# A change to a kernel

A Trainium2 kernel in Tile. Each change is traced through the code before it is run; then its result is given, and at the end why.

## The inputs

From the reference program:

~~~python
D_MODEL = 1024
BATCH = 1
SEQ = 512
DEPTH = 2
N_MIXERS = 2
N_NSA_LAYERS = (DEPTH + 1) // 2
N_HGRN_LAYERS = DEPTH // 2
NSA_HEADS = 16
NSA_KV_GROUPS = 4
NSA_GROUP_SIZE = NSA_HEADS // NSA_KV_GROUPS
NSA_HEAD_DIM = D_MODEL // NSA_HEADS
NSA_Q_DIM = NSA_HEADS * NSA_HEAD_DIM
NSA_KV_DIM = NSA_KV_GROUPS * NSA_HEAD_DIM
NSA_IN_DIM = NSA_Q_DIM + 6 * NSA_KV_DIM + 3 * NSA_HEADS
CMP_BLOCK = 32
CMP_STRIDE = 16
SEL_BLOCK = 64
N_SELECT = 8
WINDOW = 512
Q_BLOCK = 32
FORCED_SCORE = 1.0e4
REL_BUCKETS = 32
REL_MAX_DISTANCE = 1024
HGRN_EXPAND = 128
HGRN_HEADS = D_MODEL // HGRN_EXPAND
HGRN_KEY_DIM = HGRN_EXPAND
HGRN_VALUE_DIM = D_MODEL // HGRN_HEADS
HGRN_F_DIM = HGRN_HEADS * HGRN_KEY_DIM
HGRN_IN_DIM = 2 * HGRN_F_DIM + 2 * D_MODEL
HGRN_CHUNK = 32
MOE_GROUPS = 4
MOE_EXPERTS_PER_GROUP = 4
MOE_EXPERTS = MOE_GROUPS * MOE_EXPERTS_PER_GROUP
MOE_TOP_K = 2
MOE_FF = 512
MOE_ROW_BLOCK = 128
NORM_EPS = 1e-6
kernel_name = 'hybrid_nsa_hgrn2_hier_moe_adaln'
def setup_inputs(seed: int = 0) -> dict:
    key = jax.random.key(seed)
    ks = jax.random.split(key, 24)
    f32 = jnp.float32
    D = D_MODEL
    def nrm(k, shape, s):
        return jax.random.normal(k, shape, f32) * s
    return {
        'x': nrm(ks[0], (BATCH, SEQ, D), 1.0),
        'c': nrm(ks[1], (BATCH, D), 1.0),
        'ada_w': nrm(ks[2], (DEPTH, 2, D, 3 * D), 0.5 * D ** -0.5),
        'ada_b': nrm(ks[3], (DEPTH, 2, 3 * D), 0.01),
        'norm_g': 1.0 + nrm(ks[4], (DEPTH, 2, D), 0.01),
        'rel_bias': nrm(ks[5], (REL_BUCKETS, NSA_HEADS), 0.5),
        'nsa_w_in': nrm(ks[6], (N_NSA_LAYERS, D, NSA_IN_DIM), D ** -0.5),
        'nsa_q_gain': 1.0 + nrm(ks[7], (N_NSA_LAYERS, NSA_HEAD_DIM), 0.01),
        'nsa_k_gain': 1.0 + nrm(ks[8], (N_NSA_LAYERS, 3, NSA_HEAD_DIM), 0.01),
        'nsa_cmp_pe': nrm(ks[9], (N_NSA_LAYERS, 2, CMP_BLOCK, NSA_HEAD_DIM), 0.02),
        'nsa_cmp_w1': nrm(ks[10], (N_NSA_LAYERS, 2, CMP_BLOCK * NSA_HEAD_DIM, NSA_HEAD_DIM),
                          (CMP_BLOCK * NSA_HEAD_DIM) ** -0.5),
        'nsa_cmp_w2': nrm(ks[11], (N_NSA_LAYERS, 2, NSA_HEAD_DIM, NSA_HEAD_DIM), NSA_HEAD_DIM ** -0.5),
        'nsa_w_out': nrm(ks[12], (N_NSA_LAYERS, NSA_Q_DIM, D), NSA_Q_DIM ** -0.5),
        'hgrn_w_in': nrm(ks[13], (N_HGRN_LAYERS, D, HGRN_IN_DIM), D ** -0.5),
        'hgrn_lower_bounds': 1.0 + nrm(ks[14], (DEPTH, HGRN_F_DIM), 0.1),
        'hgrn_out_gain': 1.0 + nrm(ks[15], (N_HGRN_LAYERS, HGRN_VALUE_DIM), 0.01),
        'hgrn_w_out': nrm(ks[16], (N_HGRN_LAYERS, D, D), D ** -0.5),
        'moe_router_group': nrm(ks[17], (DEPTH, D, MOE_GROUPS), D ** -0.5),
        'moe_router_expert': nrm(ks[18], (DEPTH, D, MOE_EXPERTS), D ** -0.5),
        'moe_w1': nrm(ks[19], (DEPTH, MOE_EXPERTS, D, MOE_FF), D ** -0.5),
        'moe_w3': nrm(ks[20], (DEPTH, MOE_EXPERTS, D, MOE_FF), D ** -0.5),
        'moe_w2': nrm(ks[21], (DEPTH, MOE_EXPERTS, MOE_FF, D), MOE_FF ** -0.5),
    }
def setup_inputs(seed=0):
    import zlib
    import numpy as np
    out = dict(_drawn_inputs(seed))
    spreads = {}
    factors = {'ada_b': 3.454,
     'norm_g': 6.011,
     'nsa_q_gain': 8.0,
     'nsa_k_gain': 8.0,
     'nsa_cmp_pe': 8.0,
     'hgrn_lower_bounds': 8.0,
     'hgrn_out_gain': 8.0}
    for name, (base, spread) in spreads.items():
        noise = np.random.default_rng([zlib.crc32(name.encode()), seed]).standard_normal(out[name].shape)
        drawn = base * np.exp(spread * noise) if base else spread * noise
        out[name] = jnp.asarray(drawn.astype(out[name].dtype))
    for name, factor in factors.items():
        out[name] = (out[name] * factor).astype(out[name].dtype)
    return out
~~~

## The kernel

This version passes the check below. Parts that the changes do not touch are left out, as marked.

~~~python
import math
from contextlib import ExitStack
import concourse.bass as bass
import concourse.tile as tile
from concourse import mybir
from concourse.masks import make_identity
from concourse._compat import with_exitstack
F32 = mybir.dt.float32
F32R = mybir.dt.float32r
BF16 = mybir.dt.bfloat16
I32 = mybir.dt.int32
AF = mybir.ActivationFunctionType
ALU = mybir.AluOpType
AX = mybir.AxisListType
T = 512
D = 1024
NT = T // 128
NK = D // 128
# ... lines 19 to 31 left out
PINS = len(PINNED)
BEFORE = 2
HSTREAM = 1.25
HADA = 0.45
HPRIO = 600
MPRIO = 400
# ... lines 38 to 44 stand in the diff
ROWS = 1 + sum(CAPS)
SPILL = 1536
HG_RATIO = 1.3
PBUFS = 6
PSPLIT = 3
AHEAD = 2
LEAD = 44
TOGETHER = 4000
BLOCKS = {128: [(0, 64), (64, 64)], 96: [(0, 64), (64, 32)], 64: [(0, 64)]}
@with_exitstack
def kernel_body(ctx: ExitStack, tc: tile.TileContext, I, out, dbg=None, upto="all"):
    nc = tc.nc
    dbg = dbg or {}
    const = ctx.enter_context(tc.tile_pool(name="const", bufs=1))
    ring = ctx.enter_context(tc.tile_pool(name="ring", bufs=RING))
    small = ctx.enter_context(tc.tile_pool(name="small", bufs=4))
    dram = ctx.enter_context(tc.tile_pool(name="dram", bufs=1, space=bass.MemoryType.DRAM))
    psum = ctx.enter_context(tc.tile_pool(name="psum", bufs=1, space=bass.MemoryType.PSUM))
    def sb(name, side="left", bufs=1):
        return tc.tile_pool(name=name, bufs=bufs, side=side, reuse_waits="tile")
    def mm_ps(name):
        return psum.tile([128, 512], F32, tag="mm", bufs=3, name=name)
    def tp_ps(name):
        return psum.tile([128, 512], F32, tag="tp", bufs=3, name=name)
    def acc_ps(name):
        return psum.tile([128, 512], F32, tag="acc", bufs=2, name=name)
    def dump(name, ap, rows=slice(None)):
        if name in dbg:
            nc.sync.dma_start(out=dbg[name][rows], in_=ap)
    def load_w(src, pool=ring, eng=nc.sync):
        w = pool.tile([128, 8, 512], F32, tag="w", name="w")
        loads.append(eng.dma_start(out=w, in_=src))
# ... lines 77 to 79 left out
    yd = dram.tile([ROWS + SPILL, D], F32, name="yd")
    xnd = dram.tile([T, D], F32, name="xnd")
    ident = const.tile([128, 128], F32, name="ident")
# ... lines 83 to 87 left out
    def cs(name):
        a, n = CST[name]
        return cst[:, a:a + n]
# ... lines 91 to 94 left out
        nc.scalar.activation(dst, src, AF.Exp, scale=-1.0)
        nc.vector.tensor_scalar(dst, dst, 1.0, None, op0=ALU.add)
# ... lines 97 to 114 left out
    def edge(ins, other, sync=False):
        tc.add_manual_dep(ins.ins, other.ins.name,
                          mybir.DependencyInfo(mybir.DependencyClass.Sync if sync else mybir.DependencyClass.NoSync,
                                               mybir.DependencyReason.DATA), reason="side by side")
    def side_by_side(makes):
        first = last = makes[0]()
        for make in makes[1:]:
            with tc.high_priority(offset=TOGETHER):
                ins = make()
            edge(ins, last)
            last = ins
        return first
    mods = {}
# ... lines 128 to 130 left out
    def ada_parts(l, s):
        aw = I["ada_w"][l, s]
        mod = const.tile([128, 16], F32, name=f"mod{l}{s}")
        gg = const.tile([128, 2, 128], F32, name=f"gg{l}{s}")
        mods[l, s] = mod
# ... lines 136 to 144 left out
        def part(t, w):
# ... lines 146 to 155 left out
            row = small.tile([128, 128], F32, tag="adarow", bufs=2, name="adarow")
# ... lines 157 to 166 left out
    def in_turn(parts, ahead, wpool=ring):
        q = []
        for load, part in parts:
            q.append((part, load(wpool)))
            if len(q) > ahead:
                part, w = q.pop(0)
                yield from part(w)
        for part, w in q:
            yield from part(w)
    def gate_row(gg, t):
        ps = tp_ps("gate_ps")
# ... lines 178 to 189 left out
    def rms_rows(dst, src, n, order=None):
        ss = small.tile([128, 1], F32, tag="ss", name="ss")
        nc.scalar.activation(dst, src, AF.Square, accum_out=ss)
        nc.vector.tensor_scalar(ss, ss, 1.0 / n, EPS, op0=ALU.mult, op1=ALU.add)
        rs = small.tile([128, 1], F32, tag="rs", name="rs")
        normed.append(nc.gpsimd.tensor_tensor(rs, ss, mhalf, op=ALU.pow))
# ... lines 196 to 202 left out
    def norm_T(pool, work, mod, load, before=None):
        hi = pool.tile([128, NK, T], F32R, name="hThi")
        lo = pool.tile([128, NK, T], F32R, name="hTlo")
        xn = work.tile([128, NT, D], F32, name="xn")
        for t in range(NT):
            rms_rows(xn[:, t], load(work, t), D)
        blocks = [(half, k) for half in range(2) for k in range(0, NK, 2)]
        if before:
            blocks = [(half, k) for q in (0, 4) for half in range(2) for k in (q, q + 2)]
        for i, (half, k) in enumerate(blocks):
            if before and i % 4 == 0:
                before(i // 4)
            c = slice(256 * half, 256 * half + 256)
            tp = tp_ps("h_tp")
            for i in range(4):
                j, t = divmod(i, 2)
                nc.tensor.transpose(tp[:, 128 * i:128 * i + 128],
                                    xn[:, 2 * half + t, 128 * (k + j):128 * (k + j) + 128], ident)
            hf = work.tile([128, 2, 256], F32, tag="hf", bufs=3, name="hf")
            for j in range(2):
                a, m = tp[:, 256 * j:256 * j + 256], k + j
                nc.scalar.activation(hi[:, m, c], a, AF.Identity, bias=mod[:, m:m + 1], scale=mod[:, 8 + m:9 + m])
                nc.vector.tensor_scalar(hf[:, j], a, mod[:, 8 + m:9 + m], mod[:, m:m + 1], op0=ALU.mult, op1=ALU.add)
            eng = nc.gpsimd if k % 4 else nc.vector
            eng.tensor_sub(lo[:, k:k + 2, c], hf, hi[:, k:k + 2, c].bitcast(F32))
        return hi, lo
    def run(g):
        for _ in g:
# ... lines 231 to 236 left out
        for _ in main:
# ... lines 238 to 252 left out
    def proj_stream(pool, h, tiles, ws=None, last=None):
# ... lines 254 to 260 left out
        late = None
        for n, (_, pieces) in enumerate(tiles):
            nxt = []
            w = tiles[n + 1][0]() if n + 1 < len(tiles) else None
            for p, (kind, i, done) in enumerate(pieces):
# ... lines 266 to 283 left out
                late = done(ps)
# ... lines 285 to 289 left out
    def out_proj(wp, ot, wts, scale=None):
# ... lines 291 to 310 left out
        pool, gate_b, src, xs, consume = yield
        late = None
        for nh in range(2):
            nxt = []
            cs = slice(512 * nh, 512 * nh + 512)
            for t in range(NT) if nh == 0 else range(NT - 1, -1, -1):
# ... lines 317 to 325 left out
                for k in range(begun, NK):
# ... lines 327 to 329 left out
                    if late and k == LATE:
                        late()
                        late = None
# ... lines 333 to 335 left out
                if nh == 1:
                    late = consume(t, xs[t])
# ... lines 338 to 347 left out
    def nsa_heads(l, load, win, m, st, ada0, fill):
# ... lines 349 to 363 left out
        with sb("first") as wk, sb("adaw", bufs=2) as aw:
            ada0 = [ada0[i] for i in (0, 2, 1, 3)]
            xs = {t: load(wk, t) for t in range(NT)}
            early = [ada0[i][0](p) for i, p in enumerate((ring, aw, aw, ring))]
# ... lines 368 to 431 left out
        def half_tiles(half, qkv, wk):
            kT, V, qT, qhl = qkv
            def kv_done(t, ps):
# ... lines 435 to 437 left out
                def late():
# ... lines 439 to 448 left out
            def q_done(t, ps):
# ... lines 450 to 453 left out
                def late():
# ... lines 455 to 544 left out
        ot = wts = None
        last = []
        for half in range(2):
            with sb("qkv") as qp:
# ... lines 549 to 551 left out
                with sb("proj") as wk:
                    if half == 0:
                        with sb("cmp") as cp:
# ... lines 555 to 562 left out
                            w2 = cp.tile([128, 128], F32, name="cw2")
# ... lines 564 to 592 left out
                    m.otp = m.left.enter_context(sb("ot", side="right"))
                    ot = m.otp.tile([128, 8, T], F32, tag="w", name="ot")
                with sb("attn0") as av, sb("attn") as at:
                    n = (len(fill) + 1) // 2 if half == 0 else len(fill)
                    part = [fill.pop(0) for _ in range(n)]
# ... lines 598 to 601 left out
    def attend(at, av, half, qkv, kcT, vcp, G, tabd, ot, other, todo, last):
        kT, V, qT, _ = qkv
# ... lines 604 to 658 left out
        def scores(pair, br, last=None):
# ... lines 660 to 736 left out
        fronts = [scores(*u, last if u == units[0] else None) for u in units]
# ... lines 738 to 746 left out
        def advance(n):
            nonlocal done
            for _ in range(n - done):
                next(front, None)
            done = max(n, done)
        advance(steps[0])
        for i, u in enumerate(units):
            for k, _ in enumerate(values(*u)):
# ... lines 755 to 758 left out
    def hgrn(l, m0, st0, fill):
        win = I["hgrn_w_in"][0]
        with ExitStack() as st:
            pool = st.enter_context(sb("hgrn"))
            wsp = st.enter_context(sb("hsplit"))
            with sb("hfirst") as wk:
# ... lines 765 to 771 stand in the diff
            outer = ExitStack()
            m = Moe(l, outer.enter_context(sb("moe", side="right")))
            m.begin(nc.scalar)
            m.stack = outer
            m.under, m.x = m0.under, m0.x
            m.otp = m.left.enter_context(sb("hot", side="right"))
            ot = m.otp.tile([128, 8, T], F32, tag="w", name="ot")
# ... lines 779 to 782 left out
            def streamed():
                st.close()
                got.append(out_begin(wst, ot, out_weights(I["hgrn_w_out"][0]), gain))
            with sb("hwork", side="right") as wk:
                hgrn_heads(h, win, m0, ot, wk, wsp, ws0, lbc, fill, streamed)
# ... lines 788 to 793 left out
    def hgrn_load(win, c0, c1, eng=nc.sync):
        w = ring.tile([128, 8, 512], F32, tag="w", name="w")
        for i, c in enumerate((c0, c1)):
            eng.dma_start(out=w[:, :, 256 * i:256 * i + 256],
# ... lines 798 to 803 left out
        tp = tp_ps("lb_ps")
# ... lines 805 to 818 left out
    def hgrn_heads(h, win, m0, ot, wk, wsp, ws0, lbc, fill, streamed):
        parts = [{} for _ in range(4)]
# ... lines 821 to 834 left out
        def vg_done(s, t, ps):
            if t == 0:
                for n in "vg":
                    parts[s][n] = wk.tile([128, NT, 256], F32, tag=n + "S", bufs=2, name=n + "S")
# ... lines 839 to 847 left out
        tiles = []
# ... lines 849 to 890 left out
        for i, _ in enumerate(merge(heads(), ada, HADA)):
# ... lines 892 to 949 left out
    def hgrn_rest(wk, box, d, j, hd, ot):
# ... lines 951 to 984 left out
        on = wk.tile([128, NT, 128], F32, tag="on", bufs=1, name="on")
        po4 = po.rearrange("p (t d) -> p t d", t=NT)
        nc.scalar.activation(on, po4, AF.Square)
        ss = small.tile([128, 8], F32, tag="ss8", name="ss8")
        nc.vector.tensor_reduce(out=ss[:, 0:NT], in_=on, op=ALU.add, axis=AX.X)
        nc.vector.tensor_scalar(ss[:, 0:NT], ss[:, 0:NT], 1.0 / 128, EPS, op0=ALU.mult, op1=ALU.add)
        rs = small.tile([128, 8], F32, tag="rs8", name="rs8")
        nc.gpsimd.tensor_tensor(rs[:, 0:NT], ss[:, 0:NT], mhalf.to_broadcast([128, NT]), op=ALU.pow)
        yield
        yield
        nc.vector.tensor_mul(on, po4, rs[:, 0:NT, None].to_broadcast([128, NT, 128]))
        nc.vector.tensor_mul(on, on, gS[:, :, 128 * j:128 * j + 128])
        yield
        tp = tp_ps("ho_tp")
        for t in range(NT):
            nc.tensor.transpose(tp[:, 128 * t:128 * t + 128], on[:, t], ident)
        nc.scalar.activation(ot[:, hd], tp, AF.Copy)
        yield
    class Moe:
        def __init__(self, l, pool):
# ... lines 1005 to 1007 left out
            self.mod = mods[l, 1]
            self.wr = pool.tile([128, NK, 20], F32, name="wr")
            self.L = pool.tile([128, NT, 20], F32, name="logits")
            self.loaded = []
            self.loads = [(part, p) for p in range(16) for part in range(3)]
            self.in_order, self.last = False, None
        def begin(self, eng):
            l = self.l
# ... lines 1016 to 1027 stand in the diff
            self.brow = self.pool.tile([128, 20], F32, name="brow")
            nc.vector.tensor_copy(self.brow, ps[:, 0:20])
            pp = tp_ps("mp_ps")
            for i in range(4):
                for g in range(4):
                    nc.tensor.matmul(pp[32 * g:32 * g + 32, 4 * i:4 * i + 4], ident[:, i::4], self.mod[:, g::4],
# ... lines 1034 to 1037 left out
        def load(self, n, pool, eng=nc.sync):
            for _ in range(n):
                if not self.loads:
                    return
                part, p = self.loads.pop(0)
                if p >= PINS and part == 0:
# ... lines 1044 to 1046 left out
                e = slice(PINNED[p], PINNED[p] + 1) if p < PINS else bass.ds(self.eid, 1)
                w = pool.tile([128, 8, 512], F32, tag="w", name="w")
                self.load_part(w, part, e, eng)
                self.loaded.append(w)
        def load_part(self, w, part, e, eng):
            if part < 2:
                for i, name in enumerate(("moe_w1", "moe_w3")):
                    eng.dma_start(out=w[:, 4 * i:4 * i + 4].rearrange("p k n -> p (k n)"),
                                  in_=I[name][self.l, e, 512 * part:512 * part + 512]
# ... lines 1056 to 1059 left out
        def tokens(self, t, xs):
            l = self.l
            r = slice(128 * t, 128 * t + 128)
            xn = self.work.tile([128, D], F32, tag="rows", bufs=2, name="xn")
            rs = rms_rows(xn, xs, D, spread)
            self.kept = nc.scalar.dma_start(out=xnd[r], in_=xn)
            def late():
                xt = self.work.tile([128, NK, 128], F32, tag="rowsT", bufs=2, name="xt")
                for j in range(2):
                    tp = tp_ps("xt_tp")
                    for i in range(4):
                        k = 4 * j + i
                        nc.tensor.transpose(tp[:, 128 * i:128 * i + 128], xs[:, 128 * k:128 * k + 128], ident)
# ... lines 1073 to 1075 left out
                    else:
                        nc.scalar.activation(xt[:, 4 * j:4 * j + 4], src, AF.Copy)
                ps = acc_ps("lg_ps")
                for k in range(NK):
                    nc.tensor.matmul(ps[:, 0:20], xt[:, k], self.wra[:, k], start=(k == 0), stop=(k == NK - 1))
                nc.vector.scalar_tensor_tensor(self.L[:, t], ps[:, 0:20], rs, self.brow, op0=ALU.mult, op1=ALU.add)
            return late
        def first_max(self, src, tag):
# ... lines 1084 to 1088 left out
            nc.vector.tensor_tensor(oh, src, m[:, :, None].to_broadcast(b), op=ALU.is_equal)
            nc.vector.tensor_mul(oh, oh, cs("desc")[:, None, :].to_broadcast(b))
            s = pool.tile([128, NT], F32, name="s_" + tag)
            nc.vector.tensor_reduce(out=s, in_=oh, op=ALU.max, axis=AX.X)
            nc.vector.tensor_tensor(oh, oh, s[:, :, None].to_broadcast(b), op=ALU.is_equal)
            return oh, m
        def route(self):
            L = self.L
# ... lines 1097 to 1103 stand in the diff
            with sb("route") as rp:
                self.route_in(rp, L)
        def route_in(self, pool, L):
            self.rp = pool
            lg = L[:, :, 0:4]
            ohg, mg = self.first_max(lg, "g")
            pr = pool.tile([128, NT, 4, 4], F32, name="pr")
            nc.vector.tensor_mul(pr, L[:, :, 4:20].rearrange("p t (g j) -> p t j g", g=4),
                                 ohg[:, :, None, :].to_broadcast([128, NT, 4, 4]))
            le = pool.tile([128, NT, 4], F32, name="le")
            nc.vector.tensor_reduce(out=le.rearrange("p t j -> p (t j)"), in_=pr.rearrange("p t j g -> p (t j) g"),
                                    op=ALU.add, axis=AX.X)
            oh1, m1 = self.first_max(le, "1")
            l2 = pool.tile([128, NT, 4], F32, name="l2")
            nc.vector.scalar_tensor_tensor(l2, oh1, NEG, le, op0=ALU.mult, op1=ALU.add)
            oh2, m2 = self.first_max(l2, "2")
            E = []
            for k, oh in enumerate((oh1, oh2)):
                e = pool.tile([128, NT, 16], F32, name=f"E{k}")
                nc.vector.tensor_mul(e.rearrange("p t (g j) -> p t g j", g=4),
                                     ohg[:, :, :, None].to_broadcast([128, NT, 4, 4]),
                                     oh[:, :, None, :].to_broadcast([128, NT, 4, 4]))
                E.append(e)
# ... lines 1127 to 1144 left out
                nc.vector.tensor_tensor(rh, cs("iota")[:, None, :].to_broadcast([128, NT, 128]),
                                        rk[:, :, None].to_broadcast([128, NT, 128]), op=ALU.is_equal)
                nc.vector.tensor_scalar(self.VL[k][:, :, 0], E[k], cs("tok")[:, 0:1], None, op0=ALU.mult)
                nc.vector.tensor_mul(self.VL[k][:, :, 1], E[k], cs("iota")[:, 0:4, None].to_broadcast([128, NT, 16]))
# ... lines 1149 to 1152 left out
            nc.vector.tensor_sub(eg, lg, mg[:, :, None].to_broadcast([128, NT, 4]))
            nc.scalar.activation(eg, eg, AF.Exp)
            pw = pool.tile([128, NT], F32, name="pw")
            nc.vector.tensor_reduce(out=pw, in_=eg, op=ALU.add, axis=AX.X)
            v2 = pool.tile([128, NT], F32, name="v2")
            nc.vector.tensor_sub(v2, m2, m1)
            nc.scalar.activation(v2, v2, AF.Exp)
            den = pool.tile([128, NT], F32, name="den")
            nc.vector.tensor_scalar(den, v2, 1.0, None, op0=ALU.add)
            nc.vector.tensor_mul(pw, pw, den)
            nc.vector.reciprocal(pw, pw)
            nc.vector.tensor_mul(v2, pw, v2)
            cap, off = self.eoff[:, 0], self.eoff[:, 1]
            base = self.overfull(pool)
            rows = []
            for k in range(2):
                def of(src, tag):
                    tmp = pool.tile([128, NT, 16], F32, tag="rtmp", bufs=2, name="rtmp")
                    nc.vector.tensor_mul(tmp, E[k], src[:, None, :].to_broadcast([128, NT, 16]))
                    v = pool.tile([128, NT], F32, tag=tag, bufs=2, name=tag)
                    nc.vector.tensor_reduce(out=v, in_=tmp, op=ALU.add, axis=AX.X)
                    return v
                rk, over = self.rank[k], pool.tile([128, NT], F32, tag="over", bufs=2, name="over")
                row, spill = of(off, "row"), of(base, "spill")
                nc.vector.tensor_sub(rk, rk, of(cap, "tcap"))
                nc.vector.tensor_scalar(over, rk, 0.0, None, op0=ALU.is_ge)
                nc.vector.tensor_sub(spill, spill, row)
                nc.vector.tensor_mul(spill, spill, over)
# ... lines 1181 to 1200 stand in the diff
            b = [128, 16, 16]
            pm = pool.tile(b, F32, name="pm")
            nc.vector.tensor_tensor(pm, key[:, None, :].to_broadcast(b), key[:, :, None].to_broadcast(b), op=ALU.is_gt)
            pos = pool.tile([128, 16], F32, name="pos")
            nc.vector.tensor_reduce(out=pos, in_=pm, op=ALU.add, axis=AX.X)
            nc.vector.tensor_tensor(pm, pos[:, :, None].to_broadcast(b),
                                    cs("nth")[:, None, :].to_broadcast(b), op=ALU.is_equal)
            def moved(dst, src, by):
                tmp = pool.tile(b, F32, tag="pmtmp", bufs=2, name="pmtmp")
                nc.vector.tensor_mul(tmp, pm if by == "expert" else pm.rearrange("p e q -> p q e"),
                                     src[:, None, :].to_broadcast(b))
                nc.vector.tensor_reduce(out=dst, in_=tmp, op=ALU.add, axis=AX.X)
            v = pool.tile([128, 2, 16], F32, name="pmv")
            moved(v[:, 0], cs("iota")[:, 0:16], "position")
# ... lines 1215 to 1217 left out
            moved(self.eoff[:, 0], cs("cap"), "expert")
            moved(self.eoff[:, 1], cs("off"), "expert")
            nc.vector.tensor_add(self.eoff[:, 1], self.eoff[:, 1], self.eoff[:, 0])
        def slots(self, R, gidx):
# ... lines 1222 to 1226 left out
            part = small.tile([128, 16], F32, tag="tgp", bufs=2, name="tgp")
            nc.vector.tensor_copy(part, tg[:, 0:16])
            nc.vector.scalar_tensor_tensor(part, tg[:, 16:32], 128.0, part, op0=ALU.mult, op1=ALU.add)
            nc.vector.tensor_copy(gidx, part)
# ... lines 1231 to 1247 left out
        def pe(self, ins):
            if self.in_order:
                if self.last is not None:
                    edge(ins, self.last)
                self.last = ins
        def gather(self, gidx, rows):
            hg = self.work.tile([128, D], F32, tag="rows", bufs=3, name="hg")
            self.gathered = nc.gpsimd.indirect_dma_start(
                out=hg[0:rows], out_offset=None, in_=xnd[:, :],
                in_offset=bass.IndirectOffsetOnAxis(ap=gidx[0:rows], axis=0))
            return hg
        def transposed(self, hg, rows):
            hgt = self.work.tile([128, NK, 128], F32, tag="rowsT", bufs=2, name="hgt")
            for j in range(2):
                tp = tp_ps("hg_tp")
                for i in range(4):
                    k = 4 * j + i
                    self.pe(nc.tensor.transpose(tp[:, rows * i:rows * i + rows], hg[0:rows, 128 * k:128 * k + 128],
                                                ident[0:rows, 0:rows]))
                for i in range(4):
                    k = 4 * j + i
                    o, a = hgt[:, k, 0:rows], tp[:, rows * i:rows * i + rows]
                    if k % 2:
                        nc.scalar.activation(o, a, AF.Identity, bias=self.modp[:, k:k + 1], scale=self.modp[:, 8 + k:9 + k])
                    else:
                        nc.vector.tensor_scalar(o, a, self.modp[:, 8 + k:9 + k], self.modp[:, k:k + 1],
                                                op0=ALU.mult, op1=ALU.add)
            return hgt
# ... lines 1276 to 1282 stand in the diff
                w = 8 * m
                cols = [(x, c) for x in (0, 4) for c in range(0, 512, w)]
                for i in range(4):
                    k = 4 * half + i
                    for j, (x, c) in enumerate(cols):
                        self.pe(nc.tensor.matmul(ps[m * j:m * j + m, :w], hgt[:, k, r:r + m], ws[half][:, x + i, c:c + w],
                                                 start=(k == 0), stop=(k == NK - 1)))
            n = len(blocks)
# ... lines 1291 to 1293 left out
                product(0, b)
            if n == 1:
                product(1, 0)
            yield
            if n > 1:
                for b in range(n):
# ... lines 1300 to 1311 stand in the diff
                self.pe(nc.tensor.transpose(tp[:, rows * f:rows * f + rows], gt[0:rows, 128 * f:128 * f + 128],
                                            ident[0:rows, 0:rows]))
# ... lines 1314 to 1320 stand in the diff
                ps = acc_ps("y_ps")
                for f in range(4):
                    for j in range(128 // m):
                        self.pe(nc.tensor.matmul(ps[m * j:m * j + m, :w], gT[:, f, r:r + m],
# ... lines 1325 to 1332 stand in the diff
                with tc.issue_after(self.gathered.ins):
                    self.load(1, self.pools[i % len(self.pools)], nc.gpsimd if i < FIRST else nc.sync)
                i += 1
            return self.loaded[3 * e:3 * e + 3]
        def experts(self):
            S = {}
            self.in_order = True
            def step(name, p, f):
                if 0 <= p < 16:
                    S[name, p] = f(p)
            def steps(i):
                step("hg", i + 4, lambda p: self.gather(self.slot_tokens(p), CAPS[p]))
# ... lines 1345 to 1374 stand in the diff
            gT = self.hidden_T(g, 128)
            self.store(gT, ws[2], yd[bass.ds(row, 128)], BLOCKS[128])
        def rest_weights(self, pool, e):
            ws = [pool.tile([128, 8, 512], F32, name=f"o{part}") for part in range(3)]
            for part, w in enumerate(ws):
                self.load_part(w, part, bass.ds(e, 1), nc.sync)
            return ws
        def rest_table(self, pool, p):
            R = []
            for k in range(2):
                rh = pool.tile([128, NT, 128], BF16, tag="oR", bufs=2, name="oR")
                for t in range(NT):
                    nc.vector.tensor_scalar(rh[:, t], cs("iota"), 128.0 * p, self.rank[k][:, t:t + 1],
                                            op0=ALU.add, op1=ALU.is_equal)
                R.append(rh)
            self.slots(R, self.tab[:, p])
        def overfull(self, pool):
# ... lines 1392 to 1394 left out
            self.ovi = self.pool.tile([128, 50], I32, name="ovi")
            full, over, a, b, val, base = (fl[:, i] for i in range(6))
            row = cs("iota")[:, 0:16]
            nc.vector.tensor_sub(over, self.count, self.eoff[:, 0])
            nc.vector.tensor_scalar(over, over, 0.0, None, op0=ALU.max)
            nc.vector.tensor_scalar(full, over, 0.0, None, op0=ALU.is_gt)
            nc.vector.tensor_reduce(out=info[:, 48:49], in_=full, op=ALU.add, axis=AX.X)
# ... lines 1402 to 1412 left out
            nc.vector.tensor_tensor(eq, before(full)[:, None, :].to_broadcast([128, 16, 16]),
                                    row[:, :, None].to_broadcast([128, 16, 16]), op=ALU.is_equal)
            for i, src in enumerate((row, over, base)):
                nc.vector.tensor_mul(val, full, src)
                tmp = pool.tile([128, 16, 16], F32, tag="ovtmp", bufs=1, name="ovtmp")
                nc.vector.tensor_mul(tmp, eq, val[:, None, :].to_broadcast([128, 16, 16]))
                nc.vector.tensor_reduce(out=info[:, 16 * i:16 * i + 16], in_=tmp, op=ALU.add, axis=AX.X)
            nc.vector.tensor_copy(self.ovi, info)
            return base
        def overflow(self):
            l, ovi = self.l, self.ovi
            n = nc.values_load(ovi[0:1, 48:49], min_val=0, max_val=15)
            with tc.If(n > 0):
                self.tab = self.pool.tile([128, 4, 16], I32, name="tab")
                with sb("ovt") as pool:
                    self.rest_table(pool, 0)
                    with tc.If(nc.values_load(ovi[0:1, 49:50], min_val=0, max_val=T) > 128):
                        for p in range(1, 4):
                            self.rest_table(pool, p)
                with sb("ovw") as wp:
                    with tc.For_i(0, n, 1) as i:
                        e = nc.values_load(ovi[0:1, bass.ds(i, 1)], min_val=0, max_val=15)
                        c = nc.values_load(ovi[0:1, bass.ds(i + 16, 1)], min_val=0, max_val=T)
                        r = nc.values_load(ovi[0:1, bass.ds(i + 32, 1)], min_val=ROWS, max_val=ROWS + 2 * T)
                        ws = self.rest_weights(wp, e)
                        def block(p):
                            gi = wp.tile([128, 1], I32, tag="ogi", bufs=2, name="ogi")
                            nc.vector.tensor_copy(gi, self.tab[:, p, bass.ds(e, 1)])
                            self.rest(gi, r + 128 * p, ws)
                        block(0)
                        with tc.If(c > 128):
# ... lines 1444 to 1452 stand in the diff
        with ExitStack() as st:
            wpool = st.enter_context(sb("moew", bufs=RINGB - 1))
            m.pools = [m.early] * EARLY + [ring] * 2 + [wpool] * (RINGB - 1) + [m.otp]
            m.load(1, wpool)
            with tc.issue_after(m.kept.ins):
                m.load(BEFORE - 1, wpool, nc.scalar)
            m.work = st.enter_context(sb("mexp"))
            m.route()
            m.outs = st.enter_context(sb("mouts"))
            m.experts()
        m.left.close()
        with sb("mrest") as work:
            m.work = m.outs = work
# ... lines 1466 to 1468 left out
    def mix_out(l, m, ot, wts, src, front=None):
        if src is not None:
            xp = m.under.enter_context(sb("mx"))
            m.x = [xp.tile([128, D], F32, name=f"x{t}") for t in range(NT)]
        m.early = m.left.enter_context(sb("moew0", side="right", bufs=EARLY))
        m.load(EARLY, m.early)
        with ExitStack() as st:
            rest = front(st) if front else out_begin(st, ot, wts)
            wk = st.enter_context(sb("mixo"))
            m.work = wk
# ... lines 1479 to 1482 left out
    def out_begin(st, ot, wts, scale=None):
        g = out_proj(st.enter_context(sb("mixw")), ot, wts, scale)
        next(g)
        return g
    def gather_rows(y, rows, row, t):
        return nc.gpsimd.indirect_dma_start(out=y, out_offset=None, in_=rows,
# ... lines 1489 to 1499 stand in the diff
    combine = {(l, k): (const.tile([128, NT], F32, name=f"cw{l}{k}"), const.tile([128, NT], I32, name=f"cr{l}{k}"))
               for l in range(2) for k in range(2)}
    def load_x(work, t):
        xs = work.tile([128, D], F32, tag="xs", bufs=4, name="xs")
        nc.sync.dma_start(out=xs, in_=x_in[128 * t:128 * t + 128])
        return xs
    with ExitStack() as st:
        m0 = Moe(0, st.enter_context(sb("moe", side="right")))
        nsa(0, load_x, x_in, m0, first, fill)
        moe(0, m0)
# ... lines 1510 to 1519 stand in the diff
               ("tri", 128)):
    CST[_n] = (CST_N, _w)
    CST_N += _w
def _shape_consts():
    import numpy as np
    c = np.zeros((128, CST_N), np.float32)
# ... lines 1526 to 1530 left out
    put("iota", p)
# ... lines 1532 to 1539 left out
    put("cap", CAPS)
    put("off", OFFS)
# ... lines 1542 to 1573 left out
~~~

## The check

Each version is built for the chip and then run in the instruction-level simulator with its race detector on. The run must end, and the outputs must be finite and agree with the reference within bounds. A version can fail by a data race, a semaphore race, a deadlock, NaN or inf, wrong values, a read of memory that it has not written, or a refusal by the build. The simulator fills memory that was never written with NaN and refuses most reads of bytes that still belong to an earlier tile. Tile gives a tile its slot at its first write; tiles of one tag take their slots in the order in which the code first writes them, while other ready work may be reordered; a deadlock over slots is found when the kernel is built. The race detector takes semaphore waits and drains, with what follows from them, as order. Queue order serves between TensorE's matmuls and transposes, except in the row-tile case below; on another engine it does not order a compute instruction's write after an earlier compute instruction's read, whatever the distance. It also counts as data races, when nothing orders them, two engines on one PSUM bank and 32-partition quadrant, reads included; two matmuls from different row tiles of one tiling mode into one bank and quadrant; and two Pool instructions in which different Q7 cores both read or both write the same 16 partitions, the cores being counted from each operand's start partition. A wait on an engine's compute instruction covers its earlier compute instructions. Most reads of SBUF or PSUM bytes last written under another tensor's name are refused, padding included.

## Change 1, to the kernel above

~~~diff
--- before.py
+++ after.py
@@ -38,7 +38,7 @@
 LATE = 7
 OB = 2
 FIRST = 8
-LASTS = 13
+DIRECT = 14
 CAPS = [96] * 3 + [128] + [96] * 6 + [64] * 6
 OFFS = [1 + sum(CAPS[:i]) for i in range(16)]
 BY_CAP = list(range(PINS)) + sorted(range(PINS, 16), key=lambda p: -CAPS[p])
@@ -765,7 +765,7 @@
                 w = hgrn_load(win, 2048, 3072)
                 lbc = bounds(pool, wk)
                 ws0 = [split_k(wsp, w, k) for k in range(NK)]
-                h = norm_T(pool, wk, mods[l, 0], lambda work, t: moe_out(work, m0, t))
+                h = norm_T(pool, wk, mods[l, 0], lambda work, t: m0.x[t])
                 for t in range(NT):
                     dump("x2", m0.x[t], slice(128 * t, 128 * t + 128))
             st0.close()
@@ -1016,12 +1016,12 @@
             for c, name in ((slice(0, 4), "moe_router_group"), (slice(4, 20), "moe_router_expert")):
                 eng.dma_start(out=self.wr[:, :, c], in_=I[name][l].rearrange("(k p) n -> p k n", p=128))
         def prepare(self):
-            self.wra = self.pool.tile([128, NK, 20], F32, name="wra")
-            nc.vector.tensor_mul(self.wra, self.wr, self.mod[:, 8:16, None].to_broadcast([128, NK, 20]))
             ps = tp_ps("br_ps")
-            prod = small.tile([128, 20, NK], F32, tag="brp", bufs=1, name="brp")
+            prod = self.work.tile([128, 20, NK], F32, name="brp")
             nc.vector.tensor_mul(prod, self.wr.rearrange("p k n -> p n k"),
                                  self.mod[:, None, 0:NK].to_broadcast([128, 20, NK]))
+            self.wra = self.wr
+            nc.vector.tensor_mul(self.wra, self.wr, self.mod[:, 8:16, None].to_broadcast([128, NK, 20]))
             part = small.tile([128, 20], F32, tag="brs", bufs=1, name="brs")
             nc.vector.tensor_reduce(out=part, in_=prod, op=ALU.add, axis=AX.X)
             nc.tensor.matmul(ps[:, 0:20], onef.to_broadcast([128, 128]), part, start=True, stop=True)
@@ -1097,7 +1097,8 @@
             self.count = self.pool.tile([128, 16], F32, name="count")
             self.gidx = [self.pool.tile([128, 16], I32, name="gidx" + n) for n in "ep"]
             self.ids = self.pool.tile([128, 16], I32, name="ids")
-            self.beyond = self.pool.tile([128, NT], I32, name="beyond")
+            self.beyond = self.pool.tile([128, 2, NT], I32, name="beyond")
+            self.place = self.pool.tile([128, 2, NT], F32, name="place")
             self.eoff = self.pool.tile([128, 2, 16], F32, name="eoff")
             self.rank = [self.pool.tile([128, NT], F32, name=f"rank{k}") for k in range(2)]
             self.VL = [self.pool.tile([128, NT, 2, 16], BF16, name=f"VL{k}") for k in range(2)]
@@ -1181,20 +1182,12 @@
                 nc.vector.tensor_add(row, row, spill)
                 nc.vector.tensor_add(row, row, rk)
                 rows.append(row)
-            lt = pool.tile([128, 2, NT], F32, name="lt")
-            nc.vector.tensor_tensor(lt[:, 0], rows[0], rows[1], op=ALU.is_lt)
-            nc.vector.tensor_tensor(lt[:, 1], rows[0], rows[1], op=ALU.is_gt)
-            for k in range(2):
-                w = combine[self.l, k][0]
-                part = pool.tile([128, NT], F32, tag="wpart", bufs=2, name="wpart")
-                nc.vector.tensor_mul(w, lt[:, k], pw)
-                nc.vector.tensor_mul(part, lt[:, 1 - k], v2)
-                nc.vector.tensor_add(w, w, part)
-            nc.vector.tensor_tensor(combine[self.l, 1][1], rows[0], rows[1], op=ALU.max)
-            one = pool.tile([128, NT], F32, name="one")
-            nc.vector.tensor_tensor(one, rows[0], rows[1], op=ALU.min)
-            for dst, op in ((combine[self.l, 0][1], ALU.is_lt), (self.beyond, ALU.is_ge)):
-                nc.vector.scalar_tensor_tensor(dst, one, float(ROWS), one, op0=op, op1=ALU.mult)
+            for k, row in enumerate(rows):
+                w, early = combine[self.l, k]
+                nc.vector.tensor_copy(w, (pw, v2)[k])
+                nc.vector.scalar_tensor_tensor(early, row, float(OFFS[DIRECT]), row, op0=ALU.is_lt, op1=ALU.mult)
+                nc.vector.scalar_tensor_tensor(self.beyond[:, k], row, float(ROWS), row, op0=ALU.is_ge, op1=ALU.mult)
+                nc.vector.tensor_scalar(self.place[:, k], row, -float(OFFS[DIRECT]), None, op0=ALU.add)
         def order(self, pool, tok):
             key = pool.tile([128, 16], F32, name="key")
             nc.vector.scalar_tensor_tensor(key, self.count, 16.0, cs("pin"), op0=ALU.mult, op1=ALU.add)
@@ -1276,7 +1269,6 @@
         def hidden(self, hgt, ws, blocks):
             pool = self.outs
             gt = pool.tile([128, 512], F32, tag="g", bufs=1, name="g")
-            go = pool.tile([128, 512], F32, tag="go", bufs=1, name="go")
             pss = [mm_ps("h_ps") for _ in blocks]
             def product(half, b):
                 (r, m), ps = blocks[b], pss[b]
@@ -1300,12 +1292,12 @@
                     product(1, b)
             for (r, m), ps in zip(blocks, pss):
                 w = 8 * m
-                nc.scalar.activation(gt[r:r + 64, :w], ps[0:64, :w], AF.Silu)
                 for j in range(512 // w):
-                    nc.vector.tensor_mul(go[r:r + m].rearrange("q (f p) -> q p f", f=4)[:, 2 * m * j:2 * m * j + 2 * m],
-                                         ps[64 + m * j:64 + m * j + m, :w].rearrange("q (p f) -> q p f", f=4),
-                                         gt[r + m * j:r + m * j + m, :w].rearrange("q (p f) -> q p f", f=4))
-            yield go
+                    o = gt[r:r + m].rearrange("q (f p) -> q f p", f=4)[:, :, 2 * m * j:2 * m * j + 2 * m]
+                    a, b = (ps[x:x + m, :w].rearrange("q (p f) -> q f p", f=4) for x in (m * j, 64 + m * j))
+                    nc.scalar.activation(o, a, AF.Silu)
+                    nc.vector.tensor_mul(o, b, o)
+            yield gt
         def hidden_T(self, gt, rows):
             tp = tp_ps("g_tp")
             for f in range(4):
@@ -1314,7 +1306,7 @@
             gT = self.outs.tile([128, 4, 128], F32, tag="gT", bufs=1, name="gT")
             nc.scalar.activation(gT[:, :, 0:rows], tp[:, 0:4 * rows].rearrange("p (f q) -> p f q", f=4), AF.Copy)
             return gT
-        def store(self, gT, w2, dst, blocks, eng=nc.scalar):
+        def store(self, gT, w2, dst, blocks):
             w2v = w2.rearrange("p k n -> p (k n)").rearrange("p (f n) -> p f n", f=4)
             for r, m in reversed(blocks):
                 w = 8 * m
@@ -1325,8 +1317,36 @@
                                                  w2v[:, f, w * j:w * j + w], start=(f == 0), stop=(f == 3)))
                 y = self.outs.tile([128, 512], F32, tag="y", bufs=2, name="y")[:, :w]
                 self.stored = nc.vector.tensor_mul(y, ps[:, :w], self.gate_of[m])
-                for j in range(128 // m):
-                    eng.dma_start(out=dst[r:r + m, w * j:w * j + w], in_=y[m * j:m * j + m])
+                for j in range(128 // m if dst is not None else 0):
+                    nc.scalar.dma_start(out=dst[r:r + m, w * j:w * j + w], in_=y[m * j:m * j + m])
+            return y
+        def shares(self):
+            self.share = []
+            for e in range(2):
+                b = [128, NT, 2, 64]
+                parts = [self.work.tile([128, D], F32, tag="rows", bufs=3, name="hg")[:, 0:512]
+                         .rearrange("p (t u s) -> p t u s", t=NT, u=2) for _ in range(2)]
+                for k, part in enumerate(parts):
+                    nc.vector.tensor_tensor(part, cs("iota")[:, None, None, 64 * e:64 * e + 64].to_broadcast(b),
+                                            self.place[:, k, :, None, None].to_broadcast(b), op=ALU.is_equal)
+                    nc.vector.tensor_mul(part, part, combine[self.l, k][0][:, :, None, None].to_broadcast(b))
+                nc.vector.tensor_add(parts[0], parts[0], parts[1])
+                tp = tp_ps("sh_tp")
+                for t in range(NT):
+                    self.pe(nc.tensor.transpose(tp[:, 128 * t:128 * t + 128],
+                                                parts[0][:, t].rearrange("p u s -> p (u s)"), ident))
+                sh = self.outs.tile([128, T], F32, name=f"share{e}")
+                nc.scalar.activation(sh, tp, AF.Copy)
+                self.share.append(sh)
+        def direct(self, y, e):
+            for t in range(NT):
+                pss = mm_ps("di_ps"), tp_ps("di_ps")
+                for j, ps in enumerate(pss):
+                    r = slice(64 * j, 64 * j + 64)
+                    self.pe(nc.tensor.matmul(ps, self.share[e][r, 128 * t:128 * t + 128], y[r], start=True, stop=True))
+                for j, ps in enumerate(pss):
+                    xs = self.x[t][:, 512 * j:512 * j + 512]
+                    nc.vector.tensor_add(xs, xs, ps)
         def weights(self, e):
             i = len(self.loaded)
             while i < 3 * e + 3:
@@ -1345,30 +1365,37 @@
                 step("w", i + 4, self.weights)
                 step("h", i + 1, lambda p: self.hidden(S.pop(("hgt", p)), S["w", p], BLOCKS[CAPS[p]]))
                 h = S.pop(("h", i + 1), None)
-                if h:
+                late = i + 1 >= DIRECT
+                if h and not late:
                     next(h)
                 step("gT", i, lambda p: self.hidden_T(S.pop(("g", p)), CAPS[p]))
                 step("hgt", i + 2, lambda p: self.transposed(S.pop(("hg", p)), CAPS[p]))
-                if h:
+                if h and not late:
                     next(h)
                 step("y", i, lambda p: self.store(S.pop(("gT", p)), S.pop(("w", p))[2],
-                                                  yd[OFFS[p]:OFFS[p] + CAPS[p]], BLOCKS[CAPS[p]],
-                                                  nc.sync if p >= LASTS else nc.scalar))
+                                                  yd[OFFS[p]:OFFS[p] + CAPS[p]] if p < DIRECT else None, BLOCKS[CAPS[p]]))
+                if i >= DIRECT:
+                    self.direct(S["y", i], i - DIRECT)
                 if h:
-                    S["g", i + 1] = next(h)
+                    *_, S["g", i + 1] = h
             with tc.high_priority(offset=MPRIO):
                 for i in range(-4, 0):
                     steps(i)
             for i in range(0, 16):
                 steps(i)
-                if i == 14:
-                    ys = self.early.tile([128, 8, 512], F32, tag="w", name="ys").rearrange("p k n -> p (k n)")
-                    ys = [ys[:, D * t:D * t + D] for t in range(NT)]
+                if i == 4:
+                    self.shares()
+                if i == DIRECT - 1:
+                    ys = [self.pools[5].tile([128, 8, 512], F32, tag="w", name="ys").rearrange("p k n -> p (k n)")
+                          for _ in range(2)]
                     for t in range(NT):
-                        gather_rows(ys[t], yd[0:OFFS[15]], combine[self.l, 0][1], t)
-            with tc.issue_after(self.stored.ins):
-                for t in range(NT):
-                    add_rows(self.x[t], ys[t], combine[self.l, 0][0], t)
+                        for k in range(2):
+                            gather_rows(ys[k][:, D * t:D * t + D], yd[0:OFFS[DIRECT]], combine[self.l, k][1], t)
+                if i == DIRECT:
+                    with tc.issue_after(self.stored.ins):
+                        for t in range(NT):
+                            for k in range(2):
+                                add_rows(self.x[t], ys[k][:, D * t:D * t + D], combine[self.l, k][0], t)
             self.in_order = False
         def rest(self, gidx, row, ws):
             *_, g = self.hidden(self.transposed(self.gather(gidx, 128), 128), ws, BLOCKS[128])
@@ -1444,9 +1471,10 @@
                             for p in range(1, 4):
                                 block(p)
                 for t in range(NT):
-                    y = self.work.tile([128, D], F32, tag="rows", bufs=3, name="hg")
-                    gather_rows(y, yd[:, :], self.beyond, t)
-                    add_rows(self.x[t], y, combine[l, 0][0], t)
+                    for k in range(2):
+                        y = self.work.tile([128, D], F32, tag="rows", bufs=3, name="hg")
+                        gather_rows(y, yd[:, :], self.beyond[:, k], t)
+                        add_rows(self.x[t], y, combine[l, k][0], t)
     def moe(l, m):
         for t in range(NT):
             dump(f"x{2 * l + 1}", m.x[t], slice(128 * t, 128 * t + 128))
@@ -1489,11 +1517,6 @@
                                             in_offset=bass.IndirectOffsetOnAxis(ap=row[:, t:t + 1], axis=0))
     def add_rows(x, y, w, t):
         nc.vector.scalar_tensor_tensor(x, y, w[:, t:t + 1], x, op0=ALU.mult, op1=ALU.add)
-    def moe_out(pool, m, t):
-        y = pool.tile([128, D], F32, tag="yk", bufs=NT, name="yk")
-        m.gathered = gather_rows(y, yd[:, :], combine[m.l, 1][1], t)
-        add_rows(m.x[t], y, combine[m.l, 1][0], t)
-        return m.x[t]
     ada = {(l, s): ada_parts(l, s) for l in range(2) for s in range(2)}
     first = ada[0, 0][0:4]
     fill = ada[0, 0][4:6] + ada[0, 1] + ada[1, 0][0:4]
@@ -1510,10 +1533,8 @@
         m1 = hgrn(1, m0, st, ada[1, 0][4:6] + ada[1, 1])
     with m1.stack, m1.under:
         moe(1, m1)
-        with sb("last") as work:
-            for t in range(NT):
-                xs = moe_out(work, m1, t)
-                nc.sync.dma_start(out=out.rearrange("o t d -> (o t) d")[128 * t:128 * t + 128], in_=xs)
+        for t in range(NT):
+            nc.sync.dma_start(out=out.rearrange("o t d -> (o t) d")[128 * t:128 * t + 128], in_=m1.x[t])
 CST = {}
 CST_N = 0
 for _n, _w in (("desc", 4), ("iota", 128), ("tok", 4), ("hmask", 192), ("blk", 4), ("pin", 16), ("cap", 16), ("off", 16), ("nth", 16),
~~~

### Trace

1. The diff, in order.
- Constants: `LASTS` goes, `DIRECT = 14` comes.
- `hgrn` and the tail read `m.x[t]` where `moe_out` stood.
- `prepare`: `prod` moves to `self.work`, and `wra` becomes `wr` scaled in place.
- `route`: `beyond` is [128,2,NT] I32, `place` is [128,2,NT] F32.
- `route_in`: the sorting by row is replaced by one index and weight per k.
- `hidden`: `go` is dropped, Silu writes `gt` and the multiply runs in place.
- `store`: `dst` may be None, and `y` is returned.
- `shares`: two tiles of tag "rows" per trip, a `tp` bank, and outs tiles `share0`/`share1`.
- `direct`: one `mm` and one `tp` bank per t, added to `self.x`.
- `experts`: late handling of `h`, `shares()` after `steps(4)`, two `ys` tiles from `self.pools[5]`, gathers at 13, adds at 14.
- `overflow`: two gathers per t.

2. `prepare`. Does the scaled `wra` corrupt `prod`? `prod` reads `self.wr` before the in-place multiply in program order, so the tracked write-after-read keeps the bias on unscaled weights. The writer of `wr` is `begin`'s DMA. The call site of `prepare` is left out. `mix_out` sets `m.work = wk`, but whether that comes first cannot be seen.

3. Row numbers. The caps sum to 288+128+576+384 = 1376, so `ROWS` = 1377. `OFFS[14]` = 1+992+256 = 1249 and `OFFS[15]` = 1313. A row 1249..1312 gives place 0..63 and e=0; 1313..1376 gives 64..127 and e=1; a spilled row gives at least 128 and matches no iota value. `early` is the row below 1249, else 0; `beyond` is the row from 1377 on, else 0. Each route is counted exactly once. Rows 1249..1376 of `yd` are no longer written, and no index names them: the first gather's table is `yd[0:1249]`, and `beyond` holds 0 or at least 1377. The writer of row 0 is in left-out lines, and the old code also used index 0 as its empty row.

4. `hidden`, m=64: w=512, one j, a=ps[0:64], b=ps[64:128], o=gt[r:r+64] over 128 p. For m=32, r=64: w=256; j=0 has a=ps[0:32], b=ps[64:96], p 0..63; j=1 has a=ps[32:64], b=ps[96:128], p 64..127. `cols` puts (0,0),(0,256),(4,0),(4,256) on partitions 0,32,64,96, so gate and up halves match. The multiply has one PSUM and one SBUF input, which the PSUM page allows. It waits for Silu because it reads `o`. Exact in-place overlap in a two-source op does not meet the two-port overlap hazard. `gt` has one slot: `gT` i reads it before the last part of `hidden` i+1 writes the next tile. That order agrees.

5. `*_, S["g", i + 1] = h` takes the last yield, `gt`, whether or not the two `next` calls ran. At i=14, starting the late generator only there leaves its PSUM tiles to be allocated after `direct`. No loss of values.

6. `direct`. `y` for m=64 keeps columns 512j.. on partitions 64j..64j+63. `share` repeats the slots over u=0,1, so K=64 operands start together at 64j. The two row tiles write different banks (`mm`, `tp`), each evacuated by a VectorE add. Empty slots multiply finite gathered rows by 0. Values are sound if this code is reached.

7. `shares`, slot count. `gather` and `shares` share pool `self.work`, tag "rows", bufs=3. Who holds the slots after `steps(4)`? `steps(i)` gathers p=i+4 and transposes p=i+2. First trips: i=-4 gathers 0, i=-3 gathers 1, i=-2 gathers 2 and then transposes 0, so three are live at the peak, all of bufs. At i=4: hg 8 is gathered while 6 and 7 live, then `transposed` consumes 6. After `steps(4)`, hg 7 and hg 8 are live: two slots held, one free.

8. `shares` at e=0 then makes two tiles. Both are written and both are live at `nc.vector.tensor_add(parts[0], parts[0], parts[1])`. `parts[0]` takes the slot freed by hg 6. `parts[1]` needs the slot of hg 7 (or 8). Can the scheduler delay hg 8 to give its slot away? No: tiles of one tag are first written in code order, and the gather of 8 comes before. So the first write of `parts[1]` waits for the release of hg 7, whose readers are the transposes in `steps(5)`, `step("hgt", i + 2, ...)`.

9. Can those transposes be moved ahead of `shares`? Both go through `self.pe`, and `experts` set `self.in_order = True`, so `edge(ins, self.last)` puts each TensorE instruction behind the previous one. The share transposes read `parts[0]` after the add and come earlier in the chain than hg 7's. The cycle: write `parts[1]` → release hg 7 → transpose hg 7 → share transposes → add → write `parts[1]`. Taking hg 8's slot is no better, since its transposes are still later in the chain. Slot size gives no way out: `[:, 0:512]` is a view, and each tile occupies its own slot.

10. Could the count be off by one in left-out lines? The gather at i+4, the pop at i+2, bufs=3 and the call `if i == 4: self.shares()` after `steps(i)` are all printed. Nothing shown releases hg 7 early.

11. Remaining places. The `ys` tiles come from `self.pools[5]`; `EARLY`, `RING` and `RINGB` are left out, so whose slots these are cannot be settled. Gathers into `ys` follow store 13 in code and overlap its `yd` range, so they are tracked. `add_rows` and `direct` both work on VectorE over `self.x`, tracked. The final DMA reads `m1.x` within `m1.under`, still open.

12. Weighing. Index arithmetic, partition layout and the in-place Silu hold. The slot cycle in steps 8 and 9 does not depend on the schedule and is met at the build, before any value is computed. Forecast: the build finds a deadlock on tag "rows" at the first `parts[1]`.

Verdict before the run: it deadlocks (chance of passing: 6 in 100).

### Result

The version deadlocked.

~~~text
DeadlockException: Deadlock detected!
Tile hg_5810 (needed by I-5813, InstTensorTensor from kernel.py::1330) is waiting for a slot of tag 'rows' of pool 'mexp' (bufs=3); all of that tag's slots are held by hg_5535, hg_5667, hg_5809.
Tile w_5688 (needed by I-5689, InstDMACopy from kernel.py::1058) is waiting for a slot of tag 'w' (without tag= or offset=, a tile's tag is its name) of pool 'ot' (bufs=1); all of that tag's slots are held by w_5290.
If the tiles on a line above must be live at the same time, raise bufs= for their tag or give some of them another tag.
  line 1591, in kernel: with _tile.TileContext(nc) as tc:
~~~

## Trying a fix

Steps 7 to 9 found it: hg_5810 is `parts[1]` at e=0, refused a slot of "rows" (bufs=3) while hg_5535, hg_5667 and hg_5809 hold all. w_5688, waiting on w_5290, is likely stalled behind it. Each trip must need only one slot; both 512-column parts fit one row.

~~~diff
--- before.py
+++ after.py
@@ -1325,6 +1325,7 @@
             for e in range(2):
                 b = [128, NT, 2, 64]
-                parts = [self.work.tile([128, D], F32, tag="rows", bufs=3, name="hg")[:, 0:512]
-                         .rearrange("p (t u s) -> p t u s", t=NT, u=2) for _ in range(2)]
+                both = self.work.tile([128, D], F32, tag="rows", bufs=3, name="hg")
+                parts = [both[:, 512 * k:512 * k + 512].rearrange("p (t u s) -> p t u s", t=NT, u=2)
+                         for k in range(2)]
                 for k, part in enumerate(parts):
                     nc.vector.tensor_tensor(part, cs("iota")[:, None, None, 64 * e:64 * e + 64].to_broadcast(b),
~~~

At e=0 the single tile takes the slot freed by hg 6. At e=1 it can take that slot again, since the share transposes of e=0 precede hg 7's in the TensorE chain. Hg 9 can follow once e=1 releases it. No space is added. The halves are disjoint, so values stand. What remains is hidden: the slots of `self.pools[5]` for both `ys` tiles, and races in the late gathers, which this build never reached. Chance of passing: 77 in 100.

The patched version passed the check.

The run confirms that the cycle is gone, and the check finds no second fault; the patched version was not run on a chip. The patch cures the fault at no cost in tile space. "must need only one slot" is too strong: bufs=4 for "rows" would also break the cycle, its space untested.

## Why change 1 failed

A tile that finds every slot of its tag held waits until the uses of some holder have finished. It can never start if, for every holder, the forced order and the data dependencies put the last of those uses behind its own. The rule rests on the message's wording and on the `edge(ins, self.last)` chain in `pe`. Before the change only gathers took "rows" slots inside the `experts` pipeline, and each row's transposes came in time for the gather that took its slot.

On a chip. The build stops while the instructions are being ordered, so no program exists and nothing reaches a chip.

The trace in hindsight. The forecast was right by the right cause, and steps 7 to 9 decided it. Recounted: `OFFS[14]` = 1249, `OFFS[15]` = 1313, `ROWS` = 1377, all as written in step 3.

The second line, on pool `ot`, was not foreseen. It went away with a patch that touches only `shares`, which agrees with its being a consequence. Step 2's `prepare` call site and step 11's `ys` slots in `self.pools[5]` rested on left-out lines. The failing build does not settle them, but the patched version keeps both unchanged, so the check accepts them, along with the index arithmetic and the in-place Silu.

To carry over. When a change borrows tiles from a rotating tag in the middle of a software pipeline, count the slots held by entries prefetched at that point. If the new tiles that must be live together outnumber the free slots, see whether the releases that they need are chained, by a forced engine order or by data, behind the new work.
